# A change to a kernel

A Trainium2 kernel in raw Bass. Each change is traced through the code before it is run; then its result is given, and at the end why.

## The inputs

From the reference program:

~~~python
D_MODEL = 1024
BATCH = 1
SEQ = 256
DEPTH = 1
HEAD_DIM = 64
BLOCK = 128
DIL_PATTERNS = ((128, 1), (512, 4), (2048, 16))
N_DIL_GROUPS = 3
DIL_HEADS_PER_GROUP = 8
DIL_HEADS = N_DIL_GROUPS * DIL_HEADS_PER_GROUP
DIL_WIDTH = DIL_HEADS * HEAD_DIM
DIL_MERGED = DIL_HEADS_PER_GROUP * HEAD_DIM
SWA_WINDOW = 128
SWA_Q_HEADS = 16
SWA_KV_HEADS = 2
SWA_Q_WIDTH = SWA_Q_HEADS * HEAD_DIM
SWA_KV_WIDTH = SWA_KV_HEADS * HEAD_DIM
IN_WIDTHS = (DIL_WIDTH, DIL_WIDTH, DIL_WIDTH, SWA_Q_WIDTH, SWA_KV_WIDTH, SWA_KV_WIDTH, D_MODEL, D_MODEL)
IN_WIDTH = sum(IN_WIDTHS)
MOE_GROUPS = 4
EXPERTS_PER_GROUP = 8
N_EXPERTS = MOE_GROUPS * EXPERTS_PER_GROUP
TOP_K = 2
D_EXPERT = 512
RMS_EPS = 1e-6
DEPTH_2 = 2
N_EVEN = (DEPTH_2 + 1) // 2
N_ODD = DEPTH_2 // 2
POOL_DIM = D_MODEL // 2
POOL_WINDOWS = (2, 4, 8, 16)
N_POOL_GROUPS = len(POOL_WINDOWS)
POOL_GROUP_DIM = POOL_DIM // N_POOL_GROUPS
MLA_HEADS = 8
QK_NOPE_DIM = 64
QK_ROPE_DIM = 32
QK_DIM = QK_NOPE_DIM + QK_ROPE_DIM
def setup_inputs(seed=0):
    out = dict(first_inputs(seed))
    for name, value in second_inputs(seed + 1).items():
        if name != "x":
            out[name + "_2"] = value
    return out
def setup_inputs(seed=0):
    import zlib
    import numpy as np
    out = dict(_drawn_inputs(seed))
    spreads = {}
    factors = {'b_group': 5.099,
     'b_router': 3.162,
     'ev_norm_2': 4.15,
     'ev_pool_scale_2': 4.615,
     'ev_q_norm_2': 8.0,
     'ev_kv_norm_2': 8.0,
     'od_norm_2': 6.097,
     'od_b_rgate_2': 8.0,
     'od_b_igate_2': 8.0,
     'xa_norm_x_2': 8.0,
     'xa_norm_mem_2': 8.0,
     'ffn_norm_2': 3.079,
     'final_norm_2': 2.782}
    for name, (base, spread) in spreads.items():
        noise = np.random.default_rng([zlib.crc32(name.encode()), seed]).standard_normal(out[name].shape)
        drawn = base * np.exp(spread * noise) if base else spread * noise
        out[name] = __import__('jax').numpy.asarray(drawn.astype(out[name].dtype))
    for name, factor in factors.items():
        out[name] = (out[name] * factor).astype(out[name].dtype)
    return out
~~~

## The kernel

This version passes the check below. Parts that the changes do not touch are left out, as marked.

~~~python
from contextlib import ExitStack
import numpy as np
import concourse.bass as bass
from concourse import mybir
F32 = mybir.dt.float32
F32R = mybir.dt.float32r
I32 = mybir.dt.int32
ALU = mybir.AluOpType
ACT = mybir.ActivationFunctionType
AX = mybir.AxisListType
P = 128
T = 256
D = 1024
DC = D // P
# ... lines 15 to 20 left out
TILES = N_EXP
PAIRS_OUT = 2 * T
LOOP = 2
SLOTS = 64
TWICE = (PAIRS_OUT - 1) // P
HEAVY = (PAIRS_OUT - 1) // SLOTS
PASSES = TILES + TWICE
# ... lines 28 to 30 left out
MLA_H, NOPE, ROPE, QK = 8, 64, 32, 96
XA_H, XA_HD = 4, 256
EPS = 1e-6
# ... lines 34 to 38 left out
VECS = {}
# ... lines 40 to 43 left out
    VECS[_n] = (_at, _c)
    _at += _c
NV = _at
# ... lines 47 to 55 left out
    first = np.concatenate([*pats, np.eye(P),
                            np.broadcast_to(np.arange(N_GRP, 0, -1), (P, N_GRP)),
                            np.broadcast_to(np.arange(N_EXP, 0, -1), (P, N_EXP))], 1).astype(np.float32)
# ... lines 59 to 79 left out
def build(nc, t, out):
    with ExitStack() as ctx:
        def sb(name, shape, dt=F32):
            return ctx.enter_context(nc.sbuf_tensor(name, shape, dt))
# ... lines 84 to 86 left out
        arena = sb("arena", [P, 62 * T])
        def over(name, at, shape, dt):
            return nc.alloc_sbuf_tensor_at(name, shape, dt, offset=arena_at + 4 * at)
# ... lines 90 to 92 left out
        xh = sb("xh", [P, DC, T], F32R)
        xl = sb("xl", [P, DC, T], F32R)
        ah = sb("ah", [P, 4, T], F32R)
        al = sb("al", [P, 4, T], F32R)
# ... lines 97 to 103 stand in the diff
        sm = sb("sm", [P, 3, 24])
        ps = ctx.enter_context(nc.psum_tensor("ps", [P, 8, 512], F32))
        pat = c1[:, 0:1024].rearrange("p (g k) -> p g k", g=4)
        ident = c1[:, 1024:1152]
# ... lines 108 to 110 left out
        bias_row = rows[:, 16:52]
# ... lines 112 to 117 stand in the diff
            if len(shape) == 2:
                v = v.rearrange("p (a b) -> p a b", a=shape[0])
            elif len(shape) == 3:
                v = v.rearrange("p (a b c) -> p a b c", a=shape[0], b=shape[1])
            return v
        def chunks(at, n):
            return area(at, n, T)
# ... lines 125 to 131 left out
        row_no, before = route[:, 0:PAIRS_OUT], route[:, PAIRS_OUT:PAIRS_OUT + P]
# ... lines 133 to 141 left out
        gates = area(58 * T + 456, 2, 2)
# ... lines 143 to 150 left out
        both = area(58 * T + 960, SLOTS)
# ... lines 152 to 157 left out
        y_back = area(24 * T, 4, D)
# ... lines 159 to 174 left out
        rstd_two = rstd[:].unsqueeze(1).broadcast_to([P, 2, T])
        rcol = sm[:, 0, 20:22]
        mem = chunks(0, 8)
        c2 = area(45 * T, T + QK + 2 * QK + 2 + 4 * T)
        causal = c2[:, 0:T]
        swap = c2[:, T:T + QK]
# ... lines 181 to 187 stand in the diff
        lin_evac = [sem("lin_evac0"), sem("lin_evac1")]
        x_landed = [sem(f"x_landed{b}") for b in range(4)]
        consts_landed, second_landed = sem("consts_landed"), sem("second_landed")
        vec_landed, out_landed, x_again = sem("vec_landed"), sem("out_landed"), sem("x_again")
# ... lines 192 to 194 left out
        sq_ready, ss_ready, ms_ready, rstd_ready = sem("sq_ready"), sem("ss_ready"), sem("ms_ready"), sem("rstd_ready")
        h_ready, xh_ready, xl_ready = sem("h_ready"), sem("xh_ready"), sem("xl_ready")
        dve_step = sem("dve_step")
# ... lines 198 to 202 left out
        def sems(names):
            return [sem(n) for n in names.split()]
# ... lines 205 to 209 left out
        rows_chosen, gath_mm, gath_h, gath_l, tails_set, starts_there, win_h, win_l = sems(
            "rows_chosen gath_mm gath_h gath_l tails_set starts_there win_h win_l")
        store_go = sem("store_go")
        r_silu, r_hid, r_hid_mm, r_hid_h, r_hid_l, r_y, y_stored, y_scaled, y_summed, y_turned = sems(
            "r_silu r_hid r_hid_mm r_hid_h r_hid_l r_y y_stored y_scaled y_summed y_turned")
        y_landed = [sem(f"y_landed{a}") for a in range(4)]
        x_summed, sums_there = sem("x_summed"), sem("sums_there")
        col_mm, col_there, xg_ready, gate_scaled, up_scaled, gelu_done, sg_scaled, mean_there = sems(
            "col_mm col_there xg_ready gate_scaled up_scaled gelu_done sg_scaled mean_there")
        kswap_mm, kswap_there, gates_there = sems("kswap_mm kswap_there gates_there")
        pool_in, pooled_there, angles, trig, kr_there, kr_mm, kr_turned = sems(
# ... lines 221 to 226 stand in the diff
            "lam_abs lam_exp lam_scale lru_r lru_i lru_x lru_a lru_kept lru_t lru_t_max lru_root")
        result = sem("result")
        units = []
        def kview(w):
            return w.rearrange("(k p) n -> p k n", p=P)
        def cut(w, kc, step, n=None):
            v = kview(w)
            n = n or w.shape[-1]
            first = len(units)
            for a in range(0, n, step):
                b = min(a + step, n)
                units.append((v[:, :, a:b], kc, b - a))
            return range(first, len(units))
# ... lines 240 to 256 left out
        def gated_ffn(l):
            at = (len(units), D_FF // 256)
            for j in range(3 * (D_FF // 256)):
# ... lines 260 to 273 stand in the diff
        u_od = [*cut(t["od_w_in_2"][0][:, D:], DC, 256), *cut(t["od_w_in_2"][0][:, 0:D], DC, 256)]
        u_rg = len(units)
# ... lines 276 to 292 left out
        def attention(kind, l=0):
# ... lines 294 to 325 left out
            elif kind == "mla":
                for c in range(4):
                    for qt in range(2):
# ... lines 329 to 334 left out
                        steps.append(dict(nk=nk, qt=qt, scores=sc, bias="causal", merged=False, sink=None,
                                          scale=float(QK) ** -0.5, pv=pv, last=qt == 1, y=[my[:, c, :]]))
            else:
# ... lines 338 to 366 stand in the diff
            return part[:, 2 * h + k, :]
        steps_a = attention("dil") + attention("swa")
        steps_m = attention("mla")
        steps_x = [attention("xa", l) for l in range(2)]
        block = ctx.enter_context(nc.Block())
        @block.sync
# ... lines 373 to 379 stand in the diff
                elif u >= RAW:
                    sp.wait_ge(lo_ready, u - RAW + 1)
# ... lines 382 to 489 left out
        def _(pe):
# ... lines 491 to 506 left out
            def lin_bank():
                m = st["lin"]
                st["lin"] += 1
# ... lines 510 to 521 stand in the diff
# ... lines 522 to 549 left out
            def norm(c, split=True, both=False):
                for k in range(0, c, 2):
                    squares(k, c, both=both)
                st["fresh"] = split
# ... lines 554 to 588 left out
            def split_in():
                st["xl"] += 1
                pe.wait_ge(xl_ready, st["xl"])
            def all_out():
                for b in range(2):
                    pe.wait_ge(lin_evac[b], (st["lin"] + 1 - b) // 2)
# ... lines 595 to 622 left out
                        mm = nc.tensor.matmul(ps[lo:lo + w, 4 + y % 2, k * T + step["qt"] * P:k * T + step["qt"] * P + P],
                                              v, PT[s % 2][:, g * per + kt, :], start=a == 0, stop=a == len(pv) - 1)
# ... lines 625 to 684 left out
            def experts(p0):
# ... lines 686 to 809 left out
# ... lines 810 to 822 stand in the diff
# ... lines 823 to 909 left out
# ... lines 910 to 924 stand in the diff
            for h in range(MLA_H):
                mm = triple(ps[0:QK, h // 2, (h % 2) * T:(h % 2 + 1) * T],
# ... lines 927 to 929 left out
            pe.wait_ge(kr_there, 1)
            for a in range(2):
# ... lines 932 to 937 stand in the diff
# ... lines 938 to 951 left out
            for tt in range(2):
# ... lines 953 to 955 left out
# ... lines 956 to 964 stand in the diff
                for b in range(2):
                    g = 2 * half + b
                    mm = triple(o[:, b, :], [(wh[:, g, :], wl[:, g, :], ah[:, g, :], al[:, g, :])])
# ... lines 968 to 983 stand in the diff
                opening(lin_bank(), u_xa[l][0][0], xb_h, xb_l)
# ... lines 985 to 1025 left out
        def _(act):
# ... lines 1027 to 1034 left out
            def ahead(u):
                while st["hi"] < min(u + HL, st["top"]):
                    hi(st["hi"])
                    st["hi"] += 1
            def split_high(src, dst, used=None):
                st["split"] += 1
                st["want"] += 1
                act.wait_ge(h_ready, st["want"])
                if used is not None:
                    act.wait_ge(unit_used, used)
                nc.scalar.activation(dst, src, ACT.Copy).then_inc(xh_ready, 1)
            def square_sums():
                for b in range(4):
                    st["sums"] += 1
                    act.wait_ge(x_summed, st["sums"])
                    nc.scalar.activation(hbuf[:, 2 * b:2 * b + 2, :], x[:, 2 * b:2 * b + 2, :],
                                         ACT.Square).then_inc(sq_ready, 1)
# ... lines 1052 to 1069 left out
            def root():
                st["norm"] += 1
                act.wait_ge(ms_ready, st["norm"])
                nc.scalar.activation(rstd[:], rstd[:], ACT.Sqrt).then_inc(rstd_ready, 1)
# ... lines 1074 to 1076 left out
            def norm(c, split=True, scale=None, at=0, to=None):
                st["norm"] += 1
                act.wait_ge(ms_ready, st["norm"])
                s = rstd[:] if scale is None else scale
                nc.scalar.activation(s, s, ACT.Sqrt).then_inc(rstd_ready, 1)
                for k in range(at, at + c if split else 0, 2):
                    split_high(hbuf[:, k:min(k + 2, at + c), :], (to or xh)[:, k:min(k + 2, at + c), :])
            def evac(u, m, dst, func=ACT.Copy):
                act.wait_ge(unit_used, u + 1)
                nc.scalar.activation(dst, ps[:, 6 + m % 2, :].rearrange("p (c t) -> p c t", c=2),
                                     func).then_inc(lin_evac[m % 2], 1)
# ... lines 1088 to 1138 left out
            def experts(p0):
# ... lines 1140 to 1252 left out
                u = p0 + 6 * TILES
# ... lines 1254 to 1268 stand in the diff
                    nc.scalar.activation(sil[j % 2], sil[j % 2], ACT.Silu).then_inc(silu_done, 1)
                def high(j, ready, used=None, i=None):
# ... lines 1271 to 1273 left out
                    nc.scalar.activation(ah[:, 2 * (j % 2):2 * (j % 2) + 2, :],
                                         hid[j % 2].rearrange("p (c t) -> p c t", c=2), ACT.Copy).then_inc(ah_ready, 1)
# ... lines 1276 to 1353 left out
            act.wait_ge(h_ready, st["want"] + 1)
            st["want"] += 1
            act.wait_ge(rstd_ready, st["norm"])
            act.wait_ge(unit_used, u_router + 1)
            for b in range(4):
                last = nc.scalar.activation(tok_of(xh)[:, b, :, :], ps[:, b, :].rearrange("p (q k) -> p k q", k=4),
# ... lines 1360 to 1388 stand in the diff
                m = st["lin"] + half
                for b in range(2):
                    last = nc.scalar.activation(ypool[:, 2 * half + b, :],
                                                ps[:, 6 + m % 2, b * T:b * T + T], ACT.Identity,
# ... lines 1393 to 1404 stand in the diff
# ... lines 1405 to 1474 left out
        def _(dve):
            st = dict(lo=0, lin=0, step=0, split=0, norm=0, chain=0, y=0, sums=0, top=moe)
            v = nc.vector
            def link(ins):
                st["chain"] += 1
                ins.then_inc(dve_step, 1)
                dve.wait_ge(dve_step, st["chain"])
# ... lines 1482 to 1488 left out
            def ahead(u):
                while st["lo"] < min(u + HL, st["top"]):
                    lo(st["lo"])
                    st["lo"] += 1
            def split_low(src, high, low, used=None):
                st["split"] += 1
                dve.wait_ge(xh_ready, st["split"])
                if used is not None:
                    dve.wait_ge(unit_used, used)
                v.tensor_tensor(low, src, high.bitcast(F32), ALU.subtract).then_inc(xl_ready, 1)
# ... lines 1499 to 1508 left out
            def square(src, a, b):
                sq = v.tensor_tensor(hbuf[:, a:b, :], src[:, a:b, :], src[:, a:b, :], ALU.mult)
                if b - a == 2:
                    link(sq)
                    sq = v.tensor_tensor(hbuf[:, a, :], hbuf[:, a, :], hbuf[:, a + 1, :], ALU.add)
                sq.then_inc(sq_ready, 1)
# ... lines 1515 to 1535 left out
            def root(width, to, bank=5):
                st["norm"] += 1
                dve.wait_ge(ss_ready, st["norm"])
                link(v.tensor_scalar(to, ps[:, bank, 0:T], 1.0 / width, EPS, ALU.mult, ALU.add))
                v.reciprocal(to, to).then_inc(ms_ready, 1)
            def scaled(to, src, a, b, gain, scale, g=None):
                g = a if g is None else g
                for j in range(a, b):
                    last = v.scalar_tensor_tensor(out=to[:, j, :], in0=src[:, j, :], scalar=vcol(gain, g + j - a),
                                                  in1=scale, op0=ALU.mult, op1=ALU.mult)
                return last
            def bank(m):
                return ps[:, 6 + m % 2, :].rearrange("p (c t) -> p c t", c=2)
# ... lines 1549 to 1572 left out
            def all_out():
                for b in range(2):
                    dve.wait_ge(lin_evac[b], (st["lin"] + 1 - b) // 2)
# ... lines 1576 to 1597 left out
            def rooted(next_unit=None, bank=5):
# ... lines 1599 to 1601 left out
                dve.wait_ge(rstd_ready, st["norm"])
            def bias_max(s, step):
# ... lines 1604 to 1606 left out
                b, nk, n = s % 3, step["nk"], len(step["scores"])
# ... lines 1608 to 1614 stand in the diff
# ... lines 1615 to 1625 left out
                if step["sink"] is not None:
                    link(v.scalar_tensor_tensor(out=sm[:, b, 0:n], in0=sm[:, b, 0:n], scalar=step["scale"],
                                                in1=sink_row[:, step["sink"]:step["sink"] + n],
                                                op0=ALU.mult, op1=ALU.max))
                    v.tensor_scalar(sm[:, b, 3:3 + n], sm[:, b, 0:n], -1.0, None, ALU.mult).then_inc(att_max, 1)
                else:
                    v.tensor_scalar(sm[:, b, 3:3 + n], sm[:, b, 0:n], -step["scale"], None,
                                    ALU.mult).then_inc(att_max, 1)
            def probs(s, step):
# ... lines 1635 to 1640 left out
                if step["merged"]:
# ... lines 1642 to 1649 stand in the diff
# ... lines 1650 to 1673 left out
            def experts(p0):
# ... lines 1675 to 1768 left out
# ... lines 1769 to 1785 stand in the diff
# ... lines 1786 to 2021 left out
            last.then_inc(xl_ready, 1)
# ... lines 2023 to 2027 left out
            link(v.reciprocal(col(25), col(25)))
# ... lines 2029 to 2095 stand in the diff
                for k in (0, 2):
                    to = slice(at + k, at + k + 2)
                    split_low(src[:, k:k + 2, :], xh[:, to, :], xl[:, to, :], u_kv[0][-1] + 1)
            residual(u_evo, "xa_x0")
            def cross(l):
# ... lines 2101 to 2108 left out
                dve.sem_inc(h_ready, 4)
# ... lines 2110 to 2112 left out
            cross(0)
# ... lines 2114 to 2119 stand in the diff
                dve.wait_ge(unit_used, u + 1)
                v.tensor_tensor(lxb[:, 2 * a:2 * a + 2, 4:], bank(m), rstd_two, ALU.mult).then_inc(lin_evac[m % 2], 1)
                st["lin"] += 1
                dve.wait_ge(lin_evac[m % 2], m // 2 + 1)
# ... lines 2124 to 2179 left out
        def _(pool):
# ... lines 2181 to 2185 left out
            def link(ins):
                st["step"] += 1
                ins.then_inc(pool_step, 1)
                pool.wait_ge(pool_step, st["step"])
# ... lines 2190 to 2193 left out
            g.tensor_copy(xc_h[:, :, PAIRS_OUT:], wide_zeros).then_inc(tails_set, 1)
# ... lines 2195 to 2210 stand in the diff
            link(g.tensor_scalar(a0, posf[0:QK, :], freq[0:QK, 0:1], None, ALU.mult))
            link(g.tensor_copy(a1, a0))
            for dst, quarter in ((a1, 0.0), (a0, 0.25)):
# ... lines 2214 to 2216 left out
                for part in (-two_pi_hi, -float(two_pi_lo)):
                    link(g.tensor_scalar(spare[0:QK, :], n, part, None, ALU.mult))
                    link(g.tensor_tensor(dst, spare[0:QK, :], dst, ALU.add))
# ... lines 2220 to 2226 stand in the diff
            p0_, p1_, p2_ = pooled
# ... lines 2228 to 2233 left out
            pool.sem_inc(pooled_there, 1)
            pool.wait_ge(kr_turned, 1)
            g.tensor_copy(mk[NOPE:QK, :, :], kr[NOPE:QK, :].unsqueeze(1).broadcast_to([ROPE, MLA_H, T])).then_inc(
# ... lines 2237 to 2276 left out
~~~

## The check

Each version is built for the chip and then run in the instruction-level simulator with its race detector on. The run must end, and the outputs must be finite and agree with the reference within bounds. A version can fail by a data race, a semaphore race, a deadlock, NaN or inf, wrong values, a read of memory that it has not written, or a refusal by the build. The simulator fills memory that was never written with NaN and refuses most reads of bytes that still belong to an earlier tile.

## Change 1, to the kernel above

~~~diff
--- before.py
+++ after.py
@@ -97,7 +97,7 @@
         x = sb("x", [P, DC, T])
         scr = sb("scr", [P, 9 * T])
         c1 = sb("c1", [P, 1024 + P + N_GRP + N_EXP])
-        vec = sb("vec", [P, NV])
+        vec = sb("vec", [P, NV + 16])
         rows = sb("rows", [P, SWA_HEADS + N_GRP + N_EXP])
         ones = sb("ones", [P, P])
         rstd = sb("rstd", [P, T])
@@ -112,6 +112,7 @@
         def vcol(name, c):
             a = VECS[name][0] + c
             return vec[:, a:a + 1]
+        both_gains, final_part = vec[:, NV:NV + 8], vec[:, NV + 8:NV + 16]
         def area(at, *shape):
             n = int(np.prod(shape))
             v = arena[:, at:at + n]
@@ -181,7 +182,7 @@
         put = c2[:, T + QK:T + 3 * QK].rearrange("p (a b) -> p a b", a=2)
         freq = c2[:, T + 3 * QK:T + 3 * QK + 2]
         icnt = c2[:, T + 3 * QK + 2:].rearrange("p (g t) -> p g t", g=4)
-        posi, posf = area(52 * T, T), area(53 * T, T)
+        posi, posf = area(23 * T, T), area(53 * T, T)
         mem_rstd = area(52 * T, T)
         raw_landed = [sem(f"raw_landed{i}") for i in range(RAW)]
         hi_ready, lo_ready, unit_used = sem("hi_ready"), sem("lo_ready"), sem("unit_used")
@@ -221,6 +222,9 @@
             "pool_in pooled_there angles trig kr_there kr_mm kr_turned")
         mq_there, mq_mm, mq_turned, mk_mm, mk_there, mk_rope_there, kv_out = sems(
             "mq_there mq_mm mq_turned mk_mm mk_there mk_rope_there kv_out")
+        mem_landed, mem_squared, mem_mm, mem_ms, mem_root = sems("mem_landed mem_squared mem_mm mem_ms mem_root")
+        x_sq_there, x_sq_in, stat_mm, stat_ms, stat_root = sems("x_sq_there x_sq_in stat_mm stat_ms stat_root")
+        first_ms, first_root, ev_out = sems("first_ms first_root ev_out")
         pool_step = sem("pool_step")
         mem_again = sem("mem_again")
         lam_abs, lam_exp, lam_scale, lru_r, lru_i, lru_x, lru_a, lru_kept, lru_t, lru_t_max, lru_root = sems(
@@ -260,14 +264,24 @@
                 units.append(None)
             return at
         pool_w = 4 * P
+        kv_first = kview(t["xa_w_kv_2"][0])
+        u_kv = [[]]
+        def memory_weights(a):
+            u_kv[0].append(len(units))
+            units.append((kv_first[:, :, a * 256:a * 256 + 256], DC, 256))
+        for a in range(4):
+            memory_weights(a)
         u_ev = [*cut(t["ev_w_in_2"][0][:, pool_w:], DC, 256), *cut(t["ev_w_in_2"][0][:, 0:pool_w], DC, 256)]
+        memory_weights(4)
         u_qup = len(units)
         units.append((kview(t["ev_w_q_up_2"][0]), 2, 768))
+        memory_weights(5)
         u_kvup = len(units)
         units.append((kview(t["ev_w_kv_up_2"][0]), 1, 1024))
+        memory_weights(6)
         u_pool = len(units)
         units.append((t["ev_pool_w_2"][0].rearrange("g p n -> p g n"), 4, P))
-        u_kv = [cut(t["xa_w_kv_2"][0], DC, 256)]
+        memory_weights(7)
         u_evo = cut(t["ev_w_out_2"][0], DC, 256)
         u_xa = [second_attention(0)]
         ffn = [gated_ffn(0)]
@@ -338,29 +352,34 @@
                 for h in range(XA_H):
                     for qt in range(2):
                         sc = [[(xq[:, 2 * h + k, qt * P:qt * P + P], xk[:, 2 * h + k, :]) for k in range(2)]]
-                        pv = [(0, k, [(xv[l][:, kt, (2 * h + k) * P:(2 * h + k + 1) * P], 0, kt) for kt in range(2)])
+                        pv = [(0, k, [(xv[:, kt, (2 * h + k) * P:(2 * h + k + 1) * P], 0, kt) for kt in range(2)])
                               for k in range(2)]
                         steps.append(dict(nk=T, qt=qt, scores=sc, bias=None, merged=False, sink=None,
-                                          scale=float(XA_HD) ** -0.5, pv=pv, last=qt == 1,
+                                          scale=float(XA_HD) ** -0.5, pv=pv, last=qt == 1, by_key=l == 0,
                                           y=[xq[:, 2 * h, :], xq[:, 2 * h + 1, :]]))
             return steps
-        lat = chunks(25 * T, 3)
-        kr = area(28 * T, T)
+        kr = area(24 * T, T)
+        mem_sq, x_sq = chunks(8 * T, 8), chunks(24 * T, 8)
+        ev_h = over("ev_h", 8 * T, [P, DC, T], F32R)
+        ev_l = over("ev_l", 16 * T, [P, DC, T], F32R)
+        first_rstd = area(42 * T, T)
         cosr, sinr, turns, spare = area(43 * T, T), area(44 * T, T), area(41 * T, T), area(42 * T, T)
-        pooled = [area(8 * T + 1088 * b, 4, 16 + T) for b in range(3)]
-        ypool = chunks(21 * T, 4)
-        mk, mv = chunks(8 * T, 8), area(16 * T, 2, 512)
-        mq, my = chunks(33 * T, 8), chunks(41 * T, 4)
+        pooled = [area(25 * T + 1088 * b, 4, 16 + T) for b in range(3)]
+        ypool = chunks(38 * T, 4)
+        mk, mv = chunks(8 * T, 8), area(25 * T, 2, 512)
+        mq, my = chunks(54 * T, 8), chunks(29 * T, 4)
         xq, xk = chunks(8 * T, 8), chunks(0, 8)
-        xv = [area(25 * T, 2, 1024), area(16 * T, 2, 1024)]
+        xv = area(16 * T, 2, 1024)
         lgate, lxb, lxc = chunks(8 * T, 8), area(16 * T, 8, T + 4), chunks(25 * T, 8)
         lr, li, lrc = chunks(33 * T, 8), chunks(41 * T, 8), chunks(54 * T, 8)
         reset, keep, lsm = area(49 * T, T), area(51 * T, T), area(50 * T, 10, 8)
         kswap = x[:, 6:7, :]
         S = [scr[:, b * 768:(b + 1) * 768].rearrange("p (g k) -> p g k", g=3) for b in range(3)]
         PT_first = [x[:, 3 * b:3 * b + 3, :].rearrange("p c (b q) -> p (c b) q", q=P) for b in range(2)]
+        PT_mla = [area((33 + 2 * b) * T, 4, P) for b in range(2)]
         PT_later = [area((54 + 2 * b) * T, 4, P) for b in range(2)]
         hbuf = scr[:, 0:2048].rearrange("p (c t) -> p c t", c=8)
+        lat, kv_scaled, kv_rstd, q_rstd = hbuf[:, 3:6, :], hbuf[:, 6:7, :], hbuf[:, 7, :], scr[:, 2048:2304]
         sil = [scr[:, 0:512], scr[:, 512:1024]]
         hid = [scr[:, 1024:1536], scr[:, 1536:2048]]
         def lru_in(part, h, k):
@@ -373,7 +392,7 @@
         def _(sp):
             for b in range(4):
                 sp.dma_start(x[:, 2 * b:2 * b + 2, :], kview(t["xT"])[:, 2 * b:2 * b + 2, :]).then_inc(x_landed[b], 16)
-            sp.dma_start(vec[:], t["vecs"]).then_inc(vec_landed, 16)
+            sp.dma_start(vec[:, 0:NV], t["vecs"]).then_inc(vec_landed, 16)
             def load(u, src, i=None, step=6):
                 if i is not None:
                     sp.wait_ge(lo_ready, i * step + (u - RAW + 1))
@@ -510,12 +529,15 @@
                 if m >= 2:
                     pe.wait_ge(lin_evac[m % 2], m // 2)
                 return ps[:, 6 + m % 2, :].rearrange("p (c t) -> p c t", c=2)
-            def feature_unit(u, hsrc=None, lsrc=None, half=None):
+            def feature_unit(u, hsrc=None, lsrc=None, half=None, bank=None):
                 hsrc, lsrc = hsrc or xh, lsrc or xl
                 _, kc, n = units[u]
                 if half != 1:
                     weights_in(u)
-                    st["bank"] = lin_bank()
+                    if bank is None:
+                        st["bank"] = lin_bank()
+                    else:
+                        st["bank"] = ps[:, bank, :].rearrange("p (c t) -> p c t", c=2)
                 o = st["bank"]
                 wh, wl = wview(whi, u, kc, n), wview(wlo, u, kc, n)
                 for b in range(-(-n // P)) if half is None else [half]:
@@ -810,13 +832,6 @@
                 turn_hidden(TILES - 1)
                 down(0, p0 + 6 * TILES - 2, TILES - 1)
                 down(1, p0 + 6 * TILES - 1, TILES - 1)
-                for tt in range(2):
-                    pe.wait_ge(y_summed, tt + 1)
-                    for c in range(DC):
-                        o = ps[:, c // 2, (c % 2) * T + tt * P:(c % 2) * T + tt * P + P]
-                        mm = nc.tensor.transpose(o, y_back[:, 2 * tt, c * P:c * P + P], ident)
-                        if tt == 1 and c % 2 == 1:
-                            mm.then_inc(y_turned, 1)
             pe.wait_ge(ones_set, 1)
             norm(8, split=False)
             o = lin_bank()
@@ -910,15 +925,40 @@
             nc.tensor.matmul(ps[0:1, 7, 32:32 + N_EXP], start_col, at_rank, start=True,
                              stop=True).then_inc(order_mm, 1)
             experts(moe)
-            norm(8, split=False, both=True)
-            norm(8)
-            for a, u in enumerate(u_ev):
-                feature_unit(u)
-                if a == 0:
-                    norm(8, split=False)
-                elif a == 2:
-                    squares(0, 2)
-                    squares(0, 1, at=2, bank=4)
+            def memory_unit(l, a):
+                if a < 4:
+                    feature_unit(u_kv[l][a])
+                else:
+                    token_unit(u_kv[l][a])
+            st["fresh"] = True
+            for a in range(3):
+                memory_unit(0, a)
+            pe.wait_ge(mem_squared, 1)
+            pe.wait_ge(r_y, PASSES)
+            nc.tensor.matmul(ps[:, 4, 0:T], ones[:], mem_sq[:, 0, :], start=True, stop=True).then_inc(mem_mm, 1)
+            for tt in range(2):
+                pe.wait_ge(y_summed, tt + 1)
+                for c in range(DC):
+                    o = ps[:, c // 2, (c % 2) * T + tt * P:(c % 2) * T + tt * P + P]
+                    mm = nc.tensor.transpose(o, y_back[:, 2 * tt, c * P:c * P + P], ident)
+                    if tt == 1 and c % 2 == 1:
+                        mm.then_inc(y_turned, 1)
+            memory_unit(0, 3)
+            st["fresh"] = True
+            feature_unit(u_ev[0], ev_h, ev_l, bank=0)
+            feature_unit(u_ev[1], ev_h, ev_l, half=0, bank=1)
+            pe.wait_ge(x_sq_in, 1)
+            nc.tensor.matmul(ps[:, 5, 0:T], ones[:], hbuf[:, 0, :], start=True, stop=True)
+            pe.wait_ge(x_sq_in, 2)
+            nc.tensor.matmul(ps[:, 5, T:2 * T], ones[:], x_sq[:, 0, :], start=True, stop=True).then_inc(stat_mm, 1)
+            feature_unit(u_ev[1], ev_h, ev_l, half=1, bank=1)
+            feature_unit(u_ev[2], ev_h, ev_l, bank=2)
+            feature_unit(u_ev[3], ev_h, ev_l, half=0, bank=3)
+            squares(0, 2)
+            squares(0, 1, at=2, bank=4)
+            feature_unit(u_ev[3], ev_h, ev_l, half=1, bank=3)
+            memory_unit(0, 4)
+            pe.wait_ge(ev_out, 3)
             st["fresh"] = True
             weights_in(u_qup)
             wh, wl = wview(whi, u_qup, 2, 768), wview(wlo, u_qup, 2, 768)
@@ -932,6 +972,7 @@
                 mm = nc.tensor.matmul(ps[0:QK, 5, a * T:(a + 1) * T], put[0:ROPE, a, :], kr[0:ROPE, :],
                                       start=True, stop=True)
             mm.then_inc(kr_mm, 1)
+            memory_unit(0, 5)
             pe.wait_ge(kr_turned, 1)
             pe.wait_ge(mq_there, 1)
             all_out()
@@ -956,9 +997,10 @@
                 nc.tensor.matmul(o, l, vh, start=False, stop=False)
                 mm = nc.tensor.matmul(o, h, vl, start=False, stop=True)
             mm.then_inc(unit_used, 1)
+            pe.wait_ge(kv_out, 1)
+            memory_unit(0, 6)
             split_in()
             weights_in(u_pool)
-            pe.wait_ge(kv_out, 1)
             wh, wl = wview(whi, u_pool, 4, P), wview(wlo, u_pool, 4, P)
             for half in range(2):
                 o = lin_bank()
@@ -968,16 +1010,10 @@
             mm.then_inc(unit_used, 1)
             pe.wait_ge(mk_there, 1)
             pe.wait_ge(mk_rope_there, 1)
-            def memory_unit(l, a):
-                if a < 4:
-                    feature_unit(u_kv[l][a])
-                else:
-                    token_unit(u_kv[l][a])
             def memory_between(a):
-                if a == 0:
-                    split_in()
-                memory_unit(0, a)
-            attend(steps_m, PT_later, memory_between)
+                if a == 1:
+                    memory_unit(0, 7)
+            attend(steps_m, PT_mla, memory_between)
             st["fresh"] = True
             residual(u_evo)
             def cross(l):
@@ -1254,15 +1290,22 @@
                 silu_turned(PASSES - 1)
                 y_there(u - 2, TILES - 2)
                 hidden_high(TILES - 1)
+                act.wait_ge(mem_landed, 16)
+                act.wait_ge(unit_used, u - 4)
+                for a in range(4):
+                    for c in (2 * a, 2 * a + 1):
+                        last = nc.scalar.activation(xh[:, c, :], mem[:, c, :], ACT.Copy, scale=vcol("xa_m0", c))
+                    last.then_inc(xh_ready, 1)
+                st["split"] += 4
                 st["top"] = len(units)
                 hi(u)
                 hi(u + 1)
                 y_there(u, TILES - 1)
                 st["hi"] = u + 2
-                for tt in range(2):
-                    act.wait_ge(y_landed[2 * tt], 16)
-                    first = y_back[:, 2 * tt, :]
-                    nc.scalar.activation(first, first, ACT.Copy, scale=gates[:, tt, 0:1]).then_inc(y_scaled, 1)
+            def y_scale(tt):
+                act.wait_ge(y_landed[2 * tt], 16)
+                first = y_back[:, 2 * tt, :]
+                nc.scalar.activation(first, first, ACT.Copy, scale=gates[:, tt, 0:1]).then_inc(y_scaled, 1)
             def gated(p0, n, trio):
                 def gate(j, ready, i=None):
                     act.wait_ge(gate_scaled, ready)
@@ -1360,29 +1403,70 @@
                                             ACT.Copy, scale=rcol[:, b // 2:b // 2 + 1])
             last.then_inc(xh_ready, 1)
             experts(moe)
-            square_sums()
-            norm(8, split=False)
-            norm(8)
-            stage(u_ev[0:2])
-            norm(8, split=False, scale=mem_rstd)
-            stage(u_ev[2:3])
-            norm(2, to=ah)
-            norm(1, at=2, to=ah)
-            stage(u_ev[3:])
+            def memory_out(l, a):
+                u = u_kv[l][a]
+                ahead(u)
+                evac(u, st["lin"], xk[:, 2 * a:2 * a + 2, :] if a < 4 else xv[:, :, (a - 4) * 256:(a - 3) * 256])
+                st["lin"] += 1
+            ahead(u_kv[0][0])
+            act.wait_ge(mem_squared, 1)
+            memory_out(0, 0)
+            memory_out(0, 1)
+            y_scale(0)
+            ahead(u_kv[0][2])
+            y_scale(1)
+            memory_out(0, 2)
+            ahead(u_kv[0][3])
+            for b in range(4):
+                st["sums"] += 1
+                act.wait_ge(x_summed, st["sums"])
+                for c in (2 * b, 2 * b + 1):
+                    last = nc.scalar.activation(ev_h[:, c, :], x[:, c, :], ACT.Copy, scale=both_gains[:, c:c + 1])
+                last.then_inc(xh_ready, 1)
+            st["split"] += 4
+            for b in range(2):
+                last = nc.scalar.activation(hbuf[:, 4 * b:4 * b + 4, :], x[:, 4 * b:4 * b + 4, :], ACT.Square,
+                                            scale=1.0 / 32)
+            last.then_inc(x_sq_there, 1)
+            ahead(u_ev[0])
+            for c in range(DC):
+                last = nc.scalar.activation(x_sq[:, c, :], x[:, c, :], ACT.Square, scale=final_part[:, c:c + 1])
+            last.then_inc(x_sq_there, 1)
+            memory_out(0, 3)
+            act.wait_ge(mem_ms, 1)
+            nc.scalar.activation(mem_rstd, mem_rstd, ACT.Sqrt).then_inc(mem_root, 1)
+            ahead(u_ev[1])
+            act.wait_ge(stat_ms, 1)
+            nc.scalar.activation(rstd[:], rstd[:], ACT.Sqrt).then_inc(stat_root, 1)
+            st["want"] += 1
+            act.wait_ge(h_ready, st["want"])
+            for c in range(2):
+                last = nc.scalar.activation(ah[:, c, :], lat[:, c, :], ACT.Copy, scale=vcol("q_norm", c))
+            last.then_inc(xh_ready, 1)
+            st["split"] += 1
+            act.wait_ge(first_ms, 1)
+            nc.scalar.activation(first_rstd, first_rstd, ACT.Sqrt).then_inc(first_root, 1)
+            ahead(u_ev[2])
+            ahead(u_ev[3])
+            ahead(u_kv[0][4])
+            norm(2, split=False, scale=q_rstd)
+            norm(1, split=False, scale=kv_rstd)
+            split_high(kv_scaled, ah[:, 2:3, :])
+            memory_out(0, 4)
+            ahead(u_qup)
             act.wait_ge(angles, 1)
             nc.scalar.activation(sinr[0:QK, :], sinr[0:QK, :], ACT.Sin)
             nc.scalar.activation(cosr[0:QK, :], cosr[0:QK, :], ACT.Sin).then_inc(trig, 1)
-            ahead(u_qup)
             act.wait_ge(unit_used, u_qup + 1)
             nc.scalar.activation(mq[0:QK, :, :], ps[0:QK, 0:4, :].rearrange("p b (c t) -> p (b c) t", c=2),
                                  ACT.Copy).then_inc(mq_there, 1)
+            memory_out(0, 5)
             ahead(u_kvup)
             act.wait_ge(mk_mm, 1)
-            act.wait_ge(pooled_there, 1)
             nc.scalar.activation(mk[0:NOPE, :, :], ps[0:NOPE, 0:4, :].rearrange("p b (c t) -> p (b c) t", c=2),
                                  ACT.Copy).then_inc(mk_there, 1)
             split_high(ypool, ah[:], u_kvup + 1)
-            split_high(mem, xh[:], u_ev[-1] + 1)
+            memory_out(0, 6)
             ahead(u_pool)
             act.wait_ge(unit_used, u_pool + 1)
             for half in range(2):
@@ -1393,12 +1477,10 @@
                                                 scale=vcol("pool_scale", 2 * half + b))
                 last.then_inc(lin_evac[m % 2], 1)
             st["lin"] += 2
-            def memory_out(l, a):
-                u = u_kv[l][a]
-                ahead(u)
-                evac(u, st["lin"], xk[:, 2 * a:2 * a + 2, :] if a < 4 else xv[l][:, :, (a - 4) * 256:(a - 3) * 256])
-                st["lin"] += 1
-            attend(steps_m, PT_later, lambda a: memory_out(0, a))
+            def memory_last(a):
+                if a == 1:
+                    memory_out(0, 7)
+            attend(steps_m, PT_mla, memory_last)
             for src, at in ((ypool, 0), (my, 4)):
                 for k in (0, 2):
                     split_high(src[:, k:k + 2, :], xh[:, at + k:at + k + 2, :], u_kv[0][-1] + 1)
@@ -1608,7 +1690,9 @@
                 for g in range(n):
                     src = score_bank(step, g)
                     dst = S[b][:, g, 0:nk]
-                    if step["bias"] is None:
+                    if step.get("by_key"):
+                        last = v.tensor_tensor(dst, src, mem_rstd, ALU.mult)
+                    elif step["bias"] is None:
                         last = v.tensor_copy(dst, src)
                     elif step["bias"] == "causal":
                         last = v.tensor_tensor(dst, src, causal[:, T - nk:T], ALU.add)
@@ -1642,8 +1726,13 @@
                     last = v.tensor_scalar(S[b][:, 0:n, 0:nk], S[b][:, 0:n, 0:nk], sm[:, b, 9:10], None, ALU.mult)
                 else:
                     for g in range(n):
-                        last = v.tensor_scalar(S[b][:, g, 0:nk], S[b][:, g, 0:nk], sm[:, b, 9 + g:10 + g], None,
-                                               ALU.mult)
+                        if step.get("by_key"):
+                            last = v.scalar_tensor_tensor(out=S[b][:, g, 0:nk], in0=S[b][:, g, 0:nk],
+                                                          scalar=sm[:, b, 9 + g:10 + g], in1=mem_rstd,
+                                                          op0=ALU.mult, op1=ALU.mult)
+                        else:
+                            last = v.tensor_scalar(S[b][:, g, 0:nk], S[b][:, g, 0:nk], sm[:, b, 9 + g:10 + g], None,
+                                                   ALU.mult)
                 last.then_inc(att_probs, 1)
             def attend(steps, y_of, between=None):
                 base = st["step"]
@@ -1769,17 +1858,26 @@
                 hidden_turned(PASSES - 1)
                 hidden_low(TILES - 1)
                 u = p0 + 6 * TILES
+                for a in range(4):
+                    st["split"] += 1
+                    dve.wait_ge(xh_ready, st["split"])
+                    for c in (2 * a, 2 * a + 1):
+                        last = v.scalar_tensor_tensor(out=xl[:, c, :], in0=mem[:, c, :], scalar=vcol("xa_m0", c),
+                                                      in1=xh[:, c, :].bitcast(F32), op0=ALU.mult, op1=ALU.subtract)
+                    last.then_inc(xl_ready, 1)
                 st["top"] = len(units)
                 lo(u)
                 lo(u + 1)
                 st["lo"] = u + 2
-                for tt in range(2):
-                    dve.wait_ge(y_scaled, tt + 1)
-                    dve.wait_ge(y_landed[2 * tt + 1], 16)
-                    v.scalar_tensor_tensor(out=y_back[:, 2 * tt, :], in0=y_back[:, 2 * tt + 1, :],
-                                           scalar=gates[:, tt, 1:2], in1=y_back[:, 2 * tt, :], op0=ALU.mult,
-                                           op1=ALU.add).then_inc(y_summed, 1)
-                add_sums(lambda b: dve.wait_ge(y_turned, b + 1))
+                gain = lambda name: vec[:, VECS[name][0]:VECS[name][0] + DC]
+                v.tensor_tensor(both_gains, gain("g_final"), gain("ev_norm"), ALU.mult)
+                v.tensor_scalar(final_part, gain("g_final"), 1.0 / 32, None, ALU.mult)
+            def y_sum(tt):
+                dve.wait_ge(y_scaled, tt + 1)
+                dve.wait_ge(y_landed[2 * tt + 1], 16)
+                v.scalar_tensor_tensor(out=y_back[:, 2 * tt, :], in0=y_back[:, 2 * tt + 1, :],
+                                       scalar=gates[:, tt, 1:2], in1=y_back[:, 2 * tt, :], op0=ALU.mult,
+                                       op1=ALU.add).then_inc(y_summed, 1)
             def softplus():
                 lam = vec[:, VECS["lam"][0]:VECS["lam"][0] + 8]
                 row = lambda k: lsm[:, k, :]
@@ -2029,67 +2127,110 @@
             link(v.tensor_tensor(gates[:, :, 0:1], col(25), col(2), ALU.mult))
             link(v.tensor_tensor(gates[:, :, 1:2], gates[:, :, 0:1], col(24), ALU.mult))
             experts(moe)
-            link(norm(x[:], 8, D, "g_final", dst=x, squared=True))
-            norm(x[:], 8, D, "ev_norm")
-            dve.wait_ge(second_landed, 48)
-            dve.wait_ge(xl_ready, st["split"])
-            for k in range(0, DC, 2):
-                square(mem, k, k + 2)
-            for a, u in enumerate(u_ev):
-                ahead(u)
-                m = st["lin"]
-                dve.wait_ge(unit_used, u + 1)
-                if a >= 2:
-                    last = v.tensor_copy(pooled[0][:, 2 * a - 4:2 * a - 2, 16:], bank(m))
-                elif a == 0:
-                    last = v.tensor_copy(lat[:, 0:2, :], bank(m))
-                else:
-                    v.tensor_copy(lat[:, 2, :], bank(m)[:, 0, :])
-                    last = v.tensor_copy(kr[0:ROPE, :], bank(m)[0:ROPE, 1, :])
-                last.then_inc(lin_evac[m % 2], 1)
-                dve.wait_ge(lin_evac[m % 2], m // 2 + 1)
-                st["lin"] += 1
-                if a == 1:
-                    dve.wait_ge(angles, 1)
-                    root(D, mem_rstd)
-                    square(lat, 0, 2)
-                    square(lat, 2, 3)
-                    dve.sem_inc(kr_there, 1)
-                elif a == 2:
-                    norm(lat[:, 0:2, :], 2, 256, "q_norm", squared=True, parts=(ah, al))
-                    norm(lat, 1, P, "kv_norm", squared=True, at=2, bank=4, parts=(ah, al))
+            ahead(u_kv[0][0])
+            ahead(u_kv[0][1])
+            y_sum(0)
+            ahead(u_kv[0][2])
+            y_sum(1)
+            ahead(u_kv[0][3])
+            st["lin"] += 4
+            def ev_low(b):
+                st["split"] += 1
+                dve.wait_ge(xh_ready, st["split"])
+                for c in (2 * b, 2 * b + 1):
+                    last = v.scalar_tensor_tensor(out=ev_l[:, c, :], in0=x[:, c, :], scalar=both_gains[:, c:c + 1],
+                                                  in1=ev_h[:, c, :].bitcast(F32), op0=ALU.mult, op1=ALU.subtract)
+                last.then_inc(xl_ready, 1)
+            for b in range(4):
+                dve.wait_ge(y_turned, b + 1)
+                two = x[:, 2 * b:2 * b + 2, :]
+                v.tensor_tensor(two, ps[:, b, :].rearrange("p (c t) -> p c t", c=2), two, ALU.add).then_inc(x_summed, 1)
+                st["sums"] += 1
+                if b >= 1:
+                    ev_low(b - 1)
+            ev_low(3)
+            dve.wait_ge(mem_mm, 1)
+            dve.wait_ge(angles, 1)
+            link(v.tensor_scalar(mem_rstd, ps[:, 4, 0:T], 1.0 / D, EPS, ALU.mult, ALU.add))
+            v.reciprocal(mem_rstd, mem_rstd).then_inc(mem_ms, 1)
+            ahead(u_ev[0])
+            ahead(u_ev[1])
+            dve.wait_ge(stat_mm, 1)
+            link(v.tensor_scalar(first_rstd, ps[:, 5, 0:T], EPS, None, ALU.add))
+            link(v.scalar_tensor_tensor(out=rstd[:], in0=first_rstd, scalar=EPS, in1=ps[:, 5, T:2 * T], op0=ALU.mult,
+                                        op1=ALU.add))
+            v.reciprocal(rstd[:], rstd[:]).then_inc(stat_ms, 1)
+            def ev_bank(a):
+                return ps[:, a, :].rearrange("p (c t) -> p c t", c=2)
+            dve.wait_ge(stat_root, 1)
+            dve.wait_ge(unit_used, u_ev[1] + 1)
+            v.tensor_tensor(lat[:, 0:2, :], ev_bank(0), rstd_two, ALU.mult).then_inc(h_ready, 1)
+            v.tensor_tensor(lat[:, 2, :], ev_bank(1)[:, 0, :], rstd[:], ALU.mult)
+            v.tensor_tensor(kr[0:ROPE, :], ev_bank(1)[0:ROPE, 1, :], rstd[0:ROPE, :], ALU.mult).then_inc(ev_out, 1)
+            dve.wait_ge(ev_out, 1)
+            square(lat, 0, 2)
+            square(lat, 2, 3)
+            st["split"] += 1
+            dve.wait_ge(xh_ready, st["split"])
+            for c in range(2):
+                last = v.scalar_tensor_tensor(out=al[:, c, :], in0=lat[:, c, :], scalar=vcol("q_norm", c),
+                                              in1=ah[:, c, :].bitcast(F32), op0=ALU.mult, op1=ALU.subtract)
+            last.then_inc(xl_ready, 1)
+            v.reciprocal(first_rstd, first_rstd).then_inc(first_ms, 1)
+            ahead(u_ev[2])
+            dve.wait_ge(unit_used, u_ev[2] + 1)
+            v.tensor_tensor(pooled[0][:, 0:2, 16:], ev_bank(2), rstd_two, ALU.mult).then_inc(ev_out, 1)
+            ahead(u_ev[3])
+            root(256, q_rstd)
+            dve.wait_ge(unit_used, u_ev[3] + 1)
+            v.tensor_tensor(pooled[0][:, 2:4, 16:], ev_bank(3), rstd_two, ALU.mult).then_inc(ev_out, 1)
+            dve.wait_ge(ev_out, 3)
             dve.sem_inc(pool_in, 1)
-            all_out()
+            root(P, kv_rstd, 4)
+            ahead(u_kv[0][4])
+            dve.wait_ge(rstd_ready, st["norm"])
+            dve.wait_ge(second_landed, 32)
+            dve.sem_inc(kr_there, 1)
+            v.scalar_tensor_tensor(out=kv_scaled[:, 0, :], in0=lat[:, 2, :], scalar=vcol("kv_norm", 0), in1=kv_rstd,
+                                   op0=ALU.mult, op1=ALU.mult).then_inc(h_ready, 1)
+            split_low(kv_scaled, ah[:, 2:3, :], al[:, 2:3, :])
             ahead(u_qup)
+            st["lin"] += 2
             dve.wait_ge(trig, 1)
             link(v.tensor_scalar(sinr[0:QK, :], sinr[0:QK, :], freq[0:QK, 1:2], None, ALU.mult))
             dve.wait_ge(kr_mm, 1)
-            link(v.tensor_tensor(kr[0:QK, :], ps[0:QK, 5, 0:T], cosr[0:QK, :], ALU.mult))
+            v.tensor_tensor(kr[0:QK, :], ps[0:QK, 5, 0:T], cosr[0:QK, :], ALU.mult)
             link(v.tensor_tensor(hbuf[0:QK, 0, :], ps[0:QK, 5, T:2 * T], sinr[0:QK, :], ALU.mult))
-            link(v.tensor_tensor(kr[0:QK, :], kr[0:QK, :], hbuf[0:QK, 0, :], ALU.add))
-            dve.sem_inc(kr_turned, 1)
+            v.tensor_tensor(kr[0:QK, :], kr[0:QK, :], hbuf[0:QK, 0, :], ALU.add).then_inc(kr_turned, 1)
+            v.tensor_tensor(cosr[0:QK, :], cosr[0:QK, :], q_rstd[0:QK, :], ALU.mult)
+            link(v.tensor_tensor(sinr[0:QK, :], sinr[0:QK, :], q_rstd[0:QK, :], ALU.mult))
             cos8 = cosr[0:QK, :].unsqueeze(1).broadcast_to([QK, MLA_H, T])
             sin8 = sinr[0:QK, :].unsqueeze(1).broadcast_to([QK, MLA_H, T])
             dve.wait_ge(mq_there, 1)
-            link(v.tensor_tensor(hbuf[0:QK, :, :], mq[0:QK, :, :], cos8, ALU.mult))
-            ahead(u_kvup)
-            link(scaled(mem, mem, 0, DC, "xa_m0", mem_rstd))
+            v.tensor_tensor(hbuf[0:QK, :, :], mq[0:QK, :, :], cos8, ALU.mult)
+            ahead(u_kv[0][5])
+            dve.wait_ge(first_root, 1)
+            scaled(x, x, 0, DC, "g_final", first_rstd)
             dve.wait_ge(mq_mm, 1)
             link(v.tensor_tensor(mq[0:QK, :, :], ps[0:QK, 4:8, :].rearrange("p b (c t) -> p (b c) t", c=2), sin8,
                                  ALU.mult))
             v.tensor_tensor(mq[0:QK, :, :], mq[0:QK, :, :], hbuf[0:QK, :, :], ALU.add).then_inc(mq_turned, 1)
+            ahead(u_kvup)
             dve.wait_ge(pooled_there, 1)
-            dve.sem_inc(h_ready, 2)
+            dve.sem_inc(h_ready, 1)
             dve.wait_ge(unit_used, u_kvup + 1)
             v.tensor_copy(mv, ps[:, 6:8, :]).then_inc(kv_out, 1)
             split_low(ypool, ah[:], al[:], u_kvup + 1)
-            split_low(mem, xh[:], xl[:], u_ev[-1] + 1)
+            ahead(u_kv[0][6])
             ahead(u_pool)
-            st["lin"] += 2
+            st["lin"] += 3
             def memory_ahead(l, a):
                 ahead(u_kv[l][a])
                 st["lin"] += 1
-            attend(steps_m, lambda k, w: my[:, k:k + w, :], lambda a: memory_ahead(0, a))
+            def memory_last(a):
+                if a == 1:
+                    memory_ahead(0, 7)
+            attend(steps_m, lambda k, w: my[:, k:k + w, :], memory_last)
             all_out()
             dve.sem_inc(h_ready, 4)
             for src, at in ((ypool, 0), (my, 4)):
@@ -2114,6 +2255,7 @@
             gated(ffn[0][0], ffn[0][1], trio0[0], "od_norm")
             rooted(u_od[0])
             dve.wait_ge(mem_again, 16)
+            dve.wait_ge(mem_root, 1)
             for a in range(4):
                 u, m = u_od[a], st["lin"]
                 ahead(u)
@@ -2195,16 +2337,23 @@
             g.tensor_copy(xc_l[:, :, PAIRS_OUT:], wide_zeros).then_inc(tails_set, 1)
             pool.wait_ge(win_h, PASSES - 2)
             pool.wait_ge(win_l, PASSES - 2)
-            pool.dma_start(mem, kview(t["memT"])).then_inc(second_landed, 16)
+            pool.dma_start(mem, kview(t["memT"])).then_inc(mem_landed, 16)
+            pool.wait_ge(mem_landed, 16)
             pool.dma_start(c2, t["const2"]).then_inc(second_landed, 16)
             pool.dma_start(posi.bitcast(I32), t["positions_2"].partition_broadcast(P)).then_inc(second_landed, 16)
+            link(g.tensor_tensor(mem_sq, mem, mem, ALU.mult))
+            def fold(to):
+                link(g.tensor_tensor(to[:, 0:4, :], to[:, 0:4, :], to[:, 4:8, :], ALU.add))
+                link(g.tensor_tensor(to[:, 0:2, :], to[:, 0:2, :], to[:, 2:4, :], ALU.add))
+                return g.tensor_tensor(to[:, 0, :], to[:, 0, :], to[:, 1, :], ALU.add)
+            fold(mem_sq).then_inc(mem_squared, 1)
+            pool.wait_ge(second_landed, 32)
+            link(g.tensor_copy(posf, posi.bitcast(I32)))
             pool.wait_ge(y_stored, 16 * PASSES)
             for tt in range(2):
                 for k in range(2):
                     pool.indirect_dma_start(y_back[:, 2 * tt + k, :], None, compact[0:PAIRS_OUT, :],
                                             bass.IndirectOffsetOnAxis(rows_i[:, tt, k:k + 1], 0)).then_inc(y_landed[2 * tt + k], 16)
-            pool.wait_ge(second_landed, 48)
-            link(g.tensor_copy(posf, posi.bitcast(I32)))
             two_pi_hi, magic = 6.28125, 12582912.0
             two_pi_lo = 2 * np.pi - two_pi_hi
             a0, a1, n = cosr[0:QK, :], sinr[0:QK, :], turns[0:QK, :]
@@ -2220,7 +2369,11 @@
                 link(g.tensor_scalar(dst, dst, float(quarter * 2 * np.pi), 3.1415925, ALU.add, ALU.min))
                 link(g.tensor_scalar(dst, dst, -3.1415925, None, ALU.max))
             pool.sem_inc(angles, 1)
-            pool.wait_ge(x_summed, 4)
+            pool.wait_ge(x_sq_there, 1)
+            fold(hbuf).then_inc(x_sq_in, 1)
+            pool.wait_ge(x_sq_there, 2)
+            fold(x_sq).then_inc(x_sq_in, 1)
+            pool.wait_ge(x_sq_in, 2)
             for b in range(3):
                 link(g.memset(pooled[b][:, :, 0:16], 0.0))
             pool.wait_ge(pool_in, 1)
~~~

### Trace

1. Hunks in order.
- `vec` grows by 16 columns and holds `both_gains` and `final_part`; the vec DMA is cut to `0:NV`.
- `posi` moves from 52T to 23T. Thirteen semaphores are new.
- Units become kv0-3, ev0-3, kv4, qup, kv5, kvup, kv6, pool, kv7, evo.
- `xv` is one area at 16T. `lat`, `kv_scaled` and `kv_rstd` go into `hbuf`, `q_rstd` into `scr[2048:2304]`, `kr` to 24T, `pooled` to 25T, `ypool` to 38T, `mv` to 25T, `mq` to 54T, `my` to 29T, `PT_mla` to 33T. `ev_h` is at 8T, `ev_l` at 16T.
- PE: memory units start before the y transposes; ev units use banks 0-3; statistics use banks 4 and 5.
- ACT and DVE: unnormalised splits, fused double norm, by-key scores and probabilities. DVE gains a `mem_root` wait before the odd layer.
- Pool: `mem_landed`, squares with `fold`, earlier `posf`, `second_landed` now 32.

2. Unit order. Does PE consume in list order? PE runs kv0, kv1, kv2, transposes, kv3, ev0..ev3, kv4, qup, kv5, kvup, kv6, pool, kv7. The list agrees, so each `unit_used, u + 1` names the intended unit.

3. Lin counters, relative. PE takes banks for kv0-3 (0-3), kv4 (4), kv5 (5), kv6 (6), pool (7, 8), kv7 (9). ACT adds 4+1+1+1+2+1 = 10. DVE adds 4, 2, 3, 1 = 10. Pool half 1 (8) needs the evacuation of 6, which ACT does in `memory_out(0, 6)` before the pool evacuation. No stall there.

4. Is `xh` free when ACT writes the memory split? The wait is `unit_used, u - 4`. The calls `y_there(u - 2, TILES - 2)` and `y_there(u, TILES - 1)` suggest the last down units are u-2, u-1 and those before them u-4, u-3, so gate/up of the last tile end at u-5. A count of u-4 covers u-5. This reading fits; the lines using `xh` in the expert loop are left out.

5. `xk` lies over `mem` (0..8T). `memory_out(0, 0)` writes it after `mem_squared` (Pool has read mem) and `unit_used` of kv0, which needed all four `xl` pairs (DVE has read mem). ACT's own reads came earlier. Ordered.

6. `ev_h` lies over `mem_sq`. PE reads `mem_sq[:, 0, :]` before the transposes, matmuls complete in program order, and ACT writes only after `x_summed`, which follows `y_turned`. `ev_l` chunk 7 (23T..24T) lies over `posi`: Pool copies it under `link` before issuing the y gathers, and `y_landed` leads through `y_scaled`, `y_summed` and `y_turned` to `ev_low(3)`. The chain closes it.

7. `x_sq` (24T..32T) overlays `y_back[:, 0:2]`. `x_summed` 4 implies all transposes are done, and row 1 was read by DVE before `y_summed`. `pooled` starts at 25T, while PE reads only 24T..25T of `x_sq`. Pool's memsets follow its own `x_sq_in, 2`. DVE writes `kr` at 24T after `stat_root`, hence after `stat_mm`. Safe.

8. Fused norm arithmetic. With A = mean(x²), B = mean(x²g²), the product of both reciprocal roots is 1/sqrt(B + EPS(A + EPS)). `first_rstd` holds A + EPS; `rstd` holds EPS times that plus B. Scale 1/32 squared is 1/1024. x is later scaled by `g_final` and `first_rstd` after `first_root`. Values agree.

9. PSUM. Bank 4 takes `mem_mm` after `r_y, PASSES`. Is bank 0 free for ev0? Its first read needs `ev_low(0)`, issued after DVE's add from bank 0, and the later banks follow in the same manner. Squares into bank 5 wait `sq_ready`, posted after DVE read the statistics. qup into banks 0-3 waits `ev_out, 3`. The kr matmul in bank 5 waits `kr_there`, after the q root read. kv0 enters bank 6 or 7 right after the last down; whether experts leave a read open there is in left-out lines.

10. `hbuf`. Squares write rows 0-2, `lat` is rows 3-5, `kv_scaled` row 6, `kv_rstd` row 7. The cos8 product overwrites all eight after `mq_there`: ACT's reads of `lat` and `kv_scaled` were waited through `xh_ready`, PE's squares through `ss_ready`. Nothing is lost.

11. Deadlock walk, taking `ahead(u)` as converting up to u+2 once u-1 is used. ACT `ahead(u_ev[0])` needs kv3, which PE runs after the transposes with weights already split. ACT then needs `mem_ms`; DVE gives it after `ev_low(3)`, `mem_mm`, `angles`. PE between ev1 halves needs `x_sq_in` 1 and 2; Pool needs `x_sq_there`, already posted by ACT. `stat_ms`, `stat_root`, then lat, squares, ev3 half 1. ACT's `ahead(u_kv[0][4])` waits for ev3, which needs no q root. PE's `ev_out, 3` needs `ss_ready` from squares issued earlier. `kv_out` needs `pooled_there`, and Pool posts that before waiting `kr_turned`. No cycle.

12. Handshake counts. `xh_ready`: ACT posts mem 4, ev 4, lat 1, kv 1, ypool 1; DVE counts the same. `h_ready`: lat, kv, one `sem_inc`; ACT wants 3. `norm`: two roots on each side, and PE issues two closing square groups. `second_landed` now has two DMAs and both waits want 32. Balanced.

13. MLA areas: `mv` 25-29T, `my` 29-33T, `PT_mla` 33-37T, all over `pooled`, written after `pooled_there`. `mk` 8-16T is free of ev units by `kr_turned` and `mk_mm`. `xv` 16-24T follows kv4's use, after ev. `mq` ends at 62T, the arena end; the gates under it were read before `y_summed`. Disjoint where live.

14. Query rotation: `q_rstd` is multiplied into cos and sin after kr used them plain. kr's product is followed by a linked product before the add, on an in-order queue. The result is linear in q, so this is right.

15. By-key: scores have keys on the free axis and `mem_rstd` is the same on all partitions; probabilities take it for the values. Is `mem_rstd` ready in `cross(0)`? Its Sqrt precedes the `stat_root` Sqrt on ACT, whose queue the Trainium skill (PSUM page) calls strict FIFO, and DVE waited `stat_root`. The later `mem_root` wait is only a surplus.

16. `vec` extra columns: DVE writes them before `y_sum`; ACT reads after `x_summed`. The DMA into `0:NV` does not touch them. Scale operands are [P, 1] fp32, which is legal.

17. Early writes by Pool at 8T..16T (`mem_sq`), 23T (`posi`) and 53T (`posf`) come after `win_h` and `win_l` reach PASSES - 2 but before `y_stored`. The expert layout there is left out, so this stays open without evidence of a fault.

18. Weighing: no printed line yields a fault. The riskiest new access is `ev_l` over `posi` and `ev_h` over `mem_sq`, closed by `dve.wait_ge(y_turned, b + 1)`. The remaining risk is a data race on unseen expert areas or on bank 6/7. The forecast is a pass.

Verdict before the run: it passes the check (chance of passing: 76 in 100).

### Result

The version failed with a data race.

~~~text
RaceCondition: Single-core race (core 0)
WRITE(arena) without proper synchronization with prior op READ(arena) which is DVE instruction #840, but this WRITE is only synchronized with DVE instructions through #839.
Prior Instruction I-14089 : DVE TensorTensor wait:S[mq_there]>=1 out=[dt.float32@scr_set:[[2304, 96], [1, 2048]]] in=[dt.float32@arena_set+13824:[[15872, 96], [1, 2048]], dt.float32@arena_set+11008:[[15872, 96], [0, 8], [1, 256]]] op=AluOpType.mult 
Current Instruction I-14103 : DVE TensorTensor wait:S[mq_mm]>=1 out=[dt.float32@arena_set+13824:[[15872, 96], [1, 2048]]] in=[dt.float32@ps_set+2048:[[4096, 96], [1, 2048]], dt.float32@arena_set+11264:[[15872, 96], [0, 8], [1, 256]]] op=AluOpType.mult  update:S[dve_step]++1
~~~

## Trying a fix

The message sets DVE's read I-14089, instruction #840, against DVE's write I-14103, ordered only through #839. Offset 13824 is 54T, `mq`; 11008 and 11264 are 43T and 44T, `cosr` and `sinr`. So the cosine product reads `mq` into `hbuf`, and the sine product then overwrites `mq`. The change dropped `link` from the cosine product. Neither `first_root` nor `mq_mm` proves that product complete: `mq_there`, which the `mq` matmuls need, precedes it. Queue order alone is not enough. The repair must supply a completion wait between the two; restoring `link` on the reader gives it. The other dropped links hold: the `kr` cosine product and the `cosr` scaling are each followed by a linked instruction, and `scaled(x, ...)` by the linked sine product.

~~~diff
--- before.py
+++ after.py
@@ -2208,5 +2208,5 @@
             sin8 = sinr[0:QK, :].unsqueeze(1).broadcast_to([QK, MLA_H, T])
             dve.wait_ge(mq_there, 1)
-            v.tensor_tensor(hbuf[0:QK, :, :], mq[0:QK, :, :], cos8, ALU.mult)
+            link(v.tensor_tensor(hbuf[0:QK, :, :], mq[0:QK, :, :], cos8, ALU.mult))
             ahead(u_kv[0][5])
             dve.wait_ge(first_root, 1)
~~~

The restored `link` makes DVE wait for the cosine product before it goes on, so the later write of `mq` is ordered behind that read. `dve_step` and its target rise together inside `link`, no space changes, and the wait depends only on DVE itself, so no cycle arises. The risk is a second fault hidden by the first, in the MLA attention, the single `xv`, or the by-key cross attention; the printed orderings there appear sound. Chance of passing: 80 in 100.

The patched version passed the check.

The run confirms that restoring `link` on the `cos8` product clears the message and that the check then finds no other fault; it was not run on a chip. The patch cures the fault for the check, with the wait that the change had dropped. The try's list of dropped links omits the `kr` add, which the linked `sinr` scaling covers, and it counts the `cosr` scaling, which is new in the change and never had a `link`. The line that posts `mq_mm` and the waits inside `ahead` are left out; that they do not cover the product rests on the message. By the code `link(scaled(x, ...))` would also do (not run).

## Why change 1 failed

The check requires this DVE write to be synchronized with DVE's prior read, even on one engine. Before the change two links stood between this read and the write, on the `cos8` product and on `link(scaled(mem, ...))`; either protected it.

A chip is likely unharmed: the Trainium skill's PSUM page calls the VectorE queue strict FIFO, and eight `scaled` operations stand between. Its VectorE page reports stale same-engine reads after a write, which one intervening DVE op removed; here the read comes first.

On a chip. Only the checker objects to this; by the code and the pages no harm to the result on a chip follows (not run).

The trace in hindsight. No step visited the pair. Step 10 took up "The cos8 product overwrites all eight after `mq_there`", but asked only who had used `hbuf`; the same instruction's input `mq` was never followed to its next writer. Step 14 came next to the place and treated the query rotation as arithmetic; it looked for a linked product only for `kr`. Step 13 called the areas "Disjoint where live", which does not cover a rewrite of `mq` in its own area by DVE.

The diff itself shows the removal: `link(v.tensor_tensor(hbuf[0:QK, :, :], ...` became a bare call and `link(scaled(mem, ...))` gave way to a bare `scaled(x, ...)`. Listing each dropped `link` and looking for the next awaited completion before the `sin8` write would have found none in the printed lines that covers the bared product. Step 18's "no printed line yields a fault" is false, since the read, the write and the waits on `first_root` and `mq_mm` between them are printed, with no `link` among them. Its remaining risk pointed at expert areas and bank 6/7, not at this.

To carry over. When a change strips `link(...)` from raw Bass instructions, follow what the bared instruction reads to the next write of those bytes, and what it writes to their next read or write, on its own engine or another, and name the awaited increment (or, on its own engine, the explicit drain) between them; a wait for another engine's increment counts only if that post depends on the completion of the bared instruction or of a later compute instruction or drain on its engine, not merely on a later `sem_inc`.
